# Spreading the adaLN modulation matmuls through each head of the first group's attention loop on the tensor engine

A Trainium2 kernel in raw Bass, reviewed for correctness before it was run.

## The reference

~~~python
import math
import jax, jax.numpy as jnp
from jax import lax
import numpy as np
D_MODEL = 1024
BATCH = 1
SEQ = 256
DEPTH = 1
DEC_BATCH = 1
DEC_SEQ = 512
PAST_LEN = 128
POOL_WINDOWS = (2, 4, 8, 16)
N_POOL_GROUPS = 4
POOL_GROUP_DIM = D_MODEL // 8
POOL_DIM = N_POOL_GROUPS * POOL_GROUP_DIM
N_ATT_HEADS = 8
ATT_HEAD_DIM = D_MODEL // (2 * N_ATT_HEADS)
ATT_V_DIM = 2 * ATT_HEAD_DIM
ATT_DIM = N_ATT_HEADS * ATT_V_DIM
QKV_DIM = 3 * ATT_DIM
IN_DIM = POOL_DIM + QKV_DIM
ROPE_THETA = 10000.0
Q_BLOCK = 128
N_BRANCHES = 2
PEER_HEADS = 8
PEER_KEYS = 128
PEER_EXPERTS = PEER_KEYS * PEER_KEYS
PEER_TOPK = 16
PEER_KEY_DIM = 128
PEER_HALF = PEER_KEY_DIM // 2
TOKEN_CHUNK = 128
NORM_EPS = 1e-6
kernel_name = "hybrid_pool_diffattn_peer_encoder"
def _rmsnorm(x, g):
    xf = x.astype(jnp.float32)
    y = xf * lax.rsqrt(jnp.mean(xf * xf, axis=-1, keepdims=True) + NORM_EPS)
    return (y * g.astype(jnp.float32)).astype(x.dtype)
def _rope_tables(S, dtype):
    inv_freq = 1.0 / (ROPE_THETA ** (jnp.arange(0, ATT_HEAD_DIM, 2, dtype=jnp.float32) / ATT_HEAD_DIM))
    ang = jnp.arange(S, dtype=jnp.float32)[:, None] * inv_freq[None, :]
    ang = jnp.concatenate([ang, ang], axis=-1)[:, None, :]
    return jnp.cos(ang).astype(dtype), jnp.sin(ang).astype(dtype)
def _apply_rope(t, cos, sin):
    t1, t2 = jnp.split(t, 2, axis=-1)
    return t * cos + jnp.concatenate([-t2, t1], axis=-1) * sin
def _multiscale_pool(p, pool_w, pool_scale):
    B, S, _ = p.shape
    pg = p.reshape(B, S, N_POOL_GROUPS, POOL_GROUP_DIM)
    csum = jnp.cumsum(pg.astype(jnp.float32), axis=1)
    csum = jnp.concatenate([jnp.zeros_like(csum[:, :1]), csum], axis=1)
    pos = jnp.arange(S, dtype=jnp.int32)[None, :]
    win = jnp.asarray(POOL_WINDOWS, dtype=jnp.int32)[:, None]
    lo = jnp.clip(pos - win // 2, 0, S)
    hi = jnp.clip(pos + win - win // 2, 0, S)
    gidx = jnp.arange(N_POOL_GROUPS, dtype=jnp.int32)[:, None]
    wsum = csum[:, hi, gidx] - csum[:, lo, gidx]
    cnt = (hi - lo).astype(jnp.float32)[None, :, :, None]
    mean = jnp.transpose(wsum / cnt, (0, 2, 1, 3)).astype(p.dtype)
    mixed = jnp.einsum('bsgc,gce->bsge', mean - pg, pool_w)
    return mixed.reshape(B, S, POOL_DIM) * pool_scale
def _diff_attention(qkv, cos, sin, lam, g_sub, lam_init):
    B, S, _ = qkv.shape
    q, k, v = jnp.split(qkv, 3, axis=-1)
    q = _apply_rope(q.reshape(B, S, 2 * N_ATT_HEADS, ATT_HEAD_DIM), cos, sin)
    k = _apply_rope(k.reshape(B, S, 2 * N_ATT_HEADS, ATT_HEAD_DIM), cos, sin)
    v = v.reshape(B, S, N_ATT_HEADS, ATT_V_DIM)
    nb = S // Q_BLOCK
    qb = jnp.transpose(q.reshape(B, nb, Q_BLOCK, 2 * N_ATT_HEADS, ATT_HEAD_DIM), (1, 0, 2, 3, 4))
    scale = ATT_HEAD_DIM ** -0.5
    def block(q_blk):
        s = jnp.einsum('bqhd,bkhd->bhqk', q_blk, k).astype(jnp.float32) * scale
        pr = jax.nn.softmax(s, axis=-1).reshape(B, N_ATT_HEADS, 2, Q_BLOCK, S)
        a = pr[:, :, 0] - lam * pr[:, :, 1]
        return jnp.einsum('bhqk,bkhe->bqhe', a.astype(v.dtype), v)
    o = lax.map(block, qb)
    o = jnp.transpose(o, (1, 0, 2, 3, 4)).reshape(B, S, N_ATT_HEADS, ATT_V_DIM)
    o = _rmsnorm(o, g_sub) * (1.0 - lam_init)
    return o.reshape(B, S, ATT_DIM)
def _peer(h, w_q, keys, u_tab, v_tab):
    B, S, D = h.shape
    hc = h.reshape(-1, TOKEN_CHUNK, D)
    def chunk(xc):
        q = (xc @ w_q).reshape(TOKEN_CHUNK, PEER_HEADS, 2, PEER_HALF)
        s = jnp.einsum('thpd,hpnd->thpn', q, keys).astype(jnp.float32)
        top_s, top_i = lax.top_k(s, PEER_TOPK)
        cand = top_s[:, :, 0, :, None] + top_s[:, :, 1, None, :]
        best_s, best_j = lax.top_k(cand.reshape(TOKEN_CHUNK, PEER_HEADS, PEER_TOPK * PEER_TOPK), PEER_TOPK)
        i1 = jnp.take_along_axis(top_i[:, :, 0], best_j // PEER_TOPK, axis=-1)
        i2 = jnp.take_along_axis(top_i[:, :, 1], best_j % PEER_TOPK, axis=-1)
        expert = i1 * PEER_KEYS + i2
        g = jax.nn.softmax(best_s, axis=-1)
        u = jnp.take(u_tab, expert, axis=0)
        act = jax.nn.gelu(jnp.einsum('thkd,td->thk', u, xc).astype(jnp.float32), approximate=False) * g
        vv = jnp.take(v_tab, expert, axis=0)
        return jnp.einsum('thk,thkd->td', act.astype(vv.dtype), vv)
    return lax.map(chunk, hc).reshape(B, S, D)
def _trunk(x, c, w_ada, b_ada, g_norm1, w_in, pool_w, pool_scale, w_pool_out,
           lam_q1, lam_k1, lam_q2, lam_k2, g_sub, w_att_out, w_gate, b_gate, w_out,
           g_norm2, w_peer_q, peer_keys, peer_u, peer_v, g_final):
    B, S, D = x.shape
    cos, sin = _rope_tables(S, x.dtype)
    for l in range(DEPTH):
        lam_init = 0.8 - 0.6 * math.exp(-0.3 * l)
        mod = jax.nn.silu(c) @ w_ada[l] + b_ada[l]
        sh1, sc1, gt1, sh2, sc2, gt2 = [m[:, None, :] for m in jnp.split(mod, 6, axis=-1)]
        h = _rmsnorm(x, g_norm1[l]) * (1 + sc1) + sh1
        proj = h @ w_in[l]
        y_pool = _multiscale_pool(proj[..., :POOL_DIM], pool_w[l], pool_scale[l]) @ w_pool_out[l]
        lam = (jnp.exp(jnp.sum(lam_q1[l].astype(jnp.float32) * lam_k1[l].astype(jnp.float32)))
               - jnp.exp(jnp.sum(lam_q2[l].astype(jnp.float32) * lam_k2[l].astype(jnp.float32)))
               + lam_init)
        y_att = _diff_attention(proj[..., POOL_DIM:], cos, sin, lam, g_sub[l], lam_init) @ w_att_out[l]
        gates = jax.nn.sigmoid(h @ w_gate[l] + b_gate[l])
        g_pool, g_att = jnp.split(gates, N_BRANCHES, axis=-1)
        x = x + gt1 * ((g_pool * y_pool + g_att * y_att) @ w_out[l])
        h2 = _rmsnorm(x, g_norm2[l]) * (1 + sc2) + sh2
        x = x + gt2 * _peer(h2, w_peer_q[l], peer_keys[l], peer_u[l], peer_v[l])
    return _rmsnorm(x, g_final)
def setup_inputs(seed: int = 0) -> dict:
    key = jax.random.key(seed)
    ks = jax.random.split(key, 32)
    f32 = jnp.float32
    nrm = lambda k, shape, s: jax.random.normal(k, shape, dtype=f32) * s
    L, D = DEPTH, D_MODEL
    return {
        "x_prompt": nrm(ks[0], (BATCH, SEQ, D), 1.0),
        "x_sample": nrm(ks[1], (DEC_BATCH, DEC_SEQ, D), 1.0),
        "c_prompt": nrm(ks[2], (BATCH, D), 1.0),
        "c_sample": nrm(ks[3], (DEC_BATCH, D), 1.0),
        "w_ada": nrm(ks[4], (L, D, 6 * D), D ** -0.5),
        "b_ada": nrm(ks[5], (L, 6 * D), 0.02),
        "g_norm1": 1.0 + nrm(ks[6], (L, D), 0.02),
        "w_in": nrm(ks[7], (L, D, IN_DIM), D ** -0.5),
        "pool_w": nrm(ks[8], (L, N_POOL_GROUPS, POOL_GROUP_DIM, POOL_GROUP_DIM), POOL_GROUP_DIM ** -0.5),
        "pool_scale": 1.0 + nrm(ks[9], (L, POOL_DIM), 0.1),
        "w_pool_out": nrm(ks[10], (L, POOL_DIM, D), POOL_DIM ** -0.5),
        "lam_q1": nrm(ks[11], (L, ATT_HEAD_DIM), 0.1),
        "lam_k1": nrm(ks[12], (L, ATT_HEAD_DIM), 0.1),
        "lam_q2": nrm(ks[13], (L, ATT_HEAD_DIM), 0.1),
        "lam_k2": nrm(ks[14], (L, ATT_HEAD_DIM), 0.1),
        "g_sub": 1.0 + nrm(ks[15], (L, ATT_V_DIM), 0.02),
        "w_att_out": nrm(ks[16], (L, ATT_DIM, D), ATT_DIM ** -0.5),
        "w_gate": nrm(ks[17], (L, D, N_BRANCHES * D), D ** -0.5),
        "b_gate": nrm(ks[18], (L, N_BRANCHES * D), 0.02),
        "w_out": nrm(ks[19], (L, D, D), D ** -0.5),
        "g_norm2": 1.0 + nrm(ks[20], (L, D), 0.02),
        "w_peer_q": nrm(ks[21], (L, D, PEER_HEADS * PEER_KEY_DIM), D ** -0.5),
        "peer_keys": nrm(ks[22], (L, PEER_HEADS, 2, PEER_KEYS, PEER_HALF), PEER_HALF ** -0.5),
        "peer_u": nrm(ks[23], (L, PEER_EXPERTS, D), D ** -0.5),
        "peer_v": nrm(ks[24], (L, PEER_EXPERTS, D), PEER_HEADS ** -0.5),
        "g_final": 1.0 + nrm(ks[25], (D,), 0.02),
    }
def reference(x_prompt, x_sample, c_prompt, c_sample, w_ada, b_ada, g_norm1, w_in, pool_w,
              pool_scale, w_pool_out, lam_q1, lam_k1, lam_q2, lam_k2, g_sub, w_att_out,
              w_gate, b_gate, w_out, g_norm2, w_peer_q, peer_keys, peer_u, peer_v, g_final):
    y_prompt = _trunk(x_prompt, c_prompt, w_ada, b_ada, g_norm1, w_in, pool_w, pool_scale,
                      w_pool_out, lam_q1, lam_k1, lam_q2, lam_k2, g_sub, w_att_out, w_gate,
                      b_gate, w_out, g_norm2, w_peer_q, peer_keys, peer_u, peer_v, g_final)
    y_sample = _trunk(x_sample, c_sample, w_ada, b_ada, g_norm1, w_in, pool_w, pool_scale,
                      w_pool_out, lam_q1, lam_k1, lam_q2, lam_k2, g_sub, w_att_out, w_gate,
                      b_gate, w_out, g_norm2, w_peer_q, peer_keys, peer_u, peer_v, g_final)
    return (y_prompt, y_sample)
_drawn_inputs = setup_inputs
def setup_inputs(seed=0):
    import zlib
    import numpy as np
    out = dict(_drawn_inputs(seed))
    spreads = {}
    factors = {'g_norm1': 3.728,
     'lam_k1': 3.525,
     'lam_q2': 3.7,
     'lam_k2': 4.762,
     'g_sub': 15.879,
     'b_gate': 7.79,
     'g_norm2': 9.541,
     'g_final': 7.405}
    for name, (base, spread) in spreads.items():
        noise = np.random.default_rng([zlib.crc32(name.encode()), seed]).standard_normal(out[name].shape)
        drawn = base * np.exp(spread * noise) if base else spread * noise
        out[name] = __import__('jax').numpy.asarray(drawn.astype(out[name].dtype))
    for name, factor in factors.items():
        out[name] = (out[name] * factor).astype(out[name].dtype)
    return out
~~~

## The kernel before

This version passed the check below.

Parts that the change does not touch are left out, as marked.

~~~python
from contextlib import ExitStack
import numpy as np
import concourse.bass as bass
from concourse import mybir
F32 = mybir.dt.float32
F32R = mybir.dt.float32r
U32 = mybir.dt.uint32
ALU = mybir.AluOpType
ACT = mybir.ActivationFunctionType
AX = mybir.AxisListType
P = 128
D = 1024
KC = D // P
HEADS = 8
HALF = 64
TOPK = 16
SEQS = (256, 512)
SMAX = max(SEQS)
EPS = 1e-6
LAM_INIT = 0.2
WINDOWS = (2, 4, 8, 16)
PAD = 8
LROW = SMAX + 2 * PAD
TOK = 256
PASSES = sum(SEQS) // TOK
STAGE = 64
QUARTERS = TOK // STAGE
EARLY = 8
TILE = KC * P
UNIT = 4 * TILE
UNITS_ADA = 12
ADA_FIRST = 4
UNITS_GROUP = 21
SPLIT_TILES = 4 + 3 * HEADS + 2 * KC
Z_SEARCHES = 3 * (KC // 2 - 1) + 1
ARENA = 26240
NEG = -3.0e38
C_ID, C_ONE, C_ROT, C_IOTA, C_EDGE, C_N = 0, 128, 256, 384, 512, 512 + 4 * 16
V_G1, V_G2, V_BADA, V_BGATE, V_PSC, V_GSUB, V_C, V_LAM, V_N = 0, 8, 16, 64, 80, 84, 85, 101, 101 + 4 * 64
def after(eng, sem, n):
    if isinstance(n, int) and n <= 0:
        return
    eng.wait_ge(sem, n)
def build(nc, consts, params, rope, keys, pool_w, g_final, x_t, weights, table, outs):
    with ExitStack() as ctx:
        def sb(name, shape, dt=F32):
            return ctx.enter_context(nc.sbuf_tensor(name, shape, dt))
        def sem(name):
            return ctx.enter_context(nc.semaphore(name))
        def scratch(name, *shape):
            return nc.dram_tensor(name, shape, F32, kind="Internal").ap()
# ... lines 52 to 76 left out
        def trunk_sb(name, shape, dt=F32):
            return trunk_memory.enter_context(nc.sbuf_tensor(name, shape, dt))
# ... lines 79 to 112 left out
        amix_t = lay(4, SMAX)
        spare = (ovar[:, :, SEQS[0]:SEQS[0] + 2 * P], obuf[:, :, SEQS[0]:SEQS[0] + 2 * P])
        base_topk = 2 * KC * SMAX
        place[0] = base_topk
# ... lines 117 to 139 left out
        ps = ctx.enter_context(nc.psum_tensor("ps", [P, 8, 512], F32))
# ... lines 141 to 143 left out
        unit_in = [sem("unit_in0"), sem("unit_in1")]
        silu_a, silu_b, ada_in, ada_done, mod_ready = (
            sem("silu_a"), sem("silu_b"), sem("ada_in"), sem("ada_done"), sem("mod_ready"))
        lam_dot, lam_exp = sem("lam_dot"), sem("lam_exp")
        sq_ready, sq_summed, var_ready, rstd_ready, norm_done = (
# ... lines 149 to 182 left out
        STEPS = TOK // 4
# ... lines 184 to 208 left out
        zbanks = ((0, 2, 1, 3), (7, 4, 5, 6))
        ubase = [ADA_FIRST + g * UNITS_GROUP for g in range(2)]
        qbase = [0, HEADS * SEQS[0] // P]
        group_of = (0, 1, 1)
        tbase = [0, SEQS[0] // P]
        @block.sync
        def _(sp):
# ... lines 216 to 223 left out
            for g, S in enumerate(SEQS):
                if g:
                    all_done(sp)
                if g == 0:
                    sp.dma_start(hbuf[:, :, 0:S], x_t[g]).then_inc(group_in, 16)
                    for u in range(2, ADA_FIRST):
                        sp.wait_ge(ada_done, u - 1)
                        load_unit(weights[u], u % 2)
                sp.dma_start(cossin[:, :, 0:S], rope[:, :, 0:S]).then_inc(group_in, 16)
                sp.dma_start(poolw, pool_w).then_inc(group_in, 16)
                b = ubase[g]
                def load(n, used, count):
                    sp.wait_ge(used, count)
                    load_unit(weights[UNITS_ADA + n], (b + n) % 2)
                load(0, ada_done, ADA_FIRST - 1)
                load(1, ada_done, ADA_FIRST)
                load(2, p_done, 4 * g + 4)
                with sp.Fori(1, HEADS // 2) as i:
# ... lines 242 to 262 left out
                    sp.dma_start(h2_dram[g + n], obuf[:, :, n * TOK:(n + 1) * TOK]).then_inc(h2_stored, 16)
                if g + 1 < len(SEQS):
                    sp.wait_ge(x1_copied, tbase[g] + S // P)
                    sp.dma_start(hbuf[:, :, 0:SEQS[g + 1]], x_t[g + 1]).then_inc(group_in, 16)
                sp.wait_ge(gt2_copied, g + 1)
                sp.dma_start(gt2_dram[g], gt2row).then_inc(gt2_stored, 16)
                for h in range(HEADS):
                    sp.wait_ge(keyed_copied, 8 * g + h + 1)
                    dst = score_dram.rearrange("(t h) p n -> h p t n", h=HEADS)[h, :, tbase[g]:tbase[g] + S // P, :]
                    sp.dma_start(dst, sc[:, h % 2, 0:2 * S].rearrange("p (t n) -> p t n", n=2 * P)
                                 ).then_inc(scores_stored[h % 2], 16)
                for j in range(2):
                    sp.wait_ge(x1_stored[j], 16 * (tbase[g] + S // P) // 2)
                    sp.wait_ge(scores_stored[j], 64 * (g + 1))
                sp.wait_ge(h2_stored, 16 * (g + S // TOK))
                sp.wait_ge(gt2_stored, 16 * (g + 1))
            all_done(sp)
            sp.dma_start(f_gf[:], g_final).then_inc(fin_in, 16)
            sp.dma_start(f_y[:].rearrange("p a n -> p (a n)"),
                         h2_dram[0].rearrange("p k t -> p (k t)")).then_inc(h_in, 16)
            def load_tile(n, i, t):
                k = 4 * i + (t + P * n)
                after(sp, u_lo_ready, k - 3)
                after(sp, v_lo_ready, k - 3)
                sp.dma_start(raw[:, t, :], table[bass.ds(4 * i + t, 1)].rearrange("a p n -> (a p) n")
                             ).then_inc(raw_in[t], 16)
            def load_gates(n, i, pair):
                k = 4 * i + (2 * pair + P * n)
                after(sp, coef_ready, k - 2)
                src = gate_dram[n, :, :, bass.ds(4 * i + 2 * pair, 2), :].rearrange("q p j s -> p q (j s)")
                sp.dma_start(gate_in[:, pair].rearrange("p q j s -> p q (j s)"), src).then_inc(gate_loaded[pair], 16)
            def store_y(n):
                for j in range(2):
                    sp.wait_ge(y_final, 2 * n + j + 1)
                    r = (n - group_of[n]) * TOK + j * P
                    sp.dma_start(outs[group_of[n]][0, r:r + P, :], f_y[:, j, :]).then_inc(y_stored, 16)
                sp.wait_ge(y_stored, 32 * (n + 1))
            for n in range(PASSES):
                nxt = n + 1 if n + 1 < PASSES else None
                def body(i, searching):
                    for t in range(4):
                        if searching and t == 2:
                            load_scores(sp, nxt, i)
                        load_tile(n, i, t)
                        if t % 2 == 0:
                            load_gates(n, i, t // 2)
                for t in range(4):
                    load_tile(n, 0, t)
                sp.wait_ge(gates_stored[0], 32 * (n + 1))
                sp.wait_ge(gates_stored[1], 32 * n + 16)
                sp.wait_ge(gates_early, 16 * (n + 1))
                for pair in range(2):
                    load_gates(n, 0, pair)
                if nxt is not None:
                    load_scores(sp, nxt, 0)
                body(1, nxt is not None)
                sp.wait_ge(gates_stored[1], 32 * (n + 1))
                if n:
                    store_y(n - 1)
                sp.dma_start(f_gt2[:], gt2_dram[group_of[n]]).then_inc(fin_in, 16)
                for j in range(2):
                    sp.dma_start(f_x1[:, j, :], x1_dram[2 * n + j]).then_inc(fin_in, 16)
                if nxt is not None:
                    if n == 0:
                        sp.wait_ge(h_lo_ready, 1)
                    sp.dma_start(f_y[:].rearrange("p a n -> p (a n)"),
                                 h2_dram[nxt].rearrange("p k t -> p (k t)")).then_inc(h_in, 16)
                    with sp.Fori(2, 16) as i:
                        body(i, True)
                    with sp.Fori(16, 32) as i:
                        body(i, False)
                else:
                    with sp.Fori(2, 32) as i:
                        body(i, False)
            store_y(PASSES - 1)
        @block.tensor
        def _(pe):
            mm = nc.tensor.matmul
            pe.wait_ge(consts_in, 32)
            pe.wait_ge(silu_b, 1)
            def modulation(bank, u, tile):
                for i in range(4):
                    for k in range(KC):
                        last = mm(ps[:, bank, bass.ds(8 * u + 2 * i, 2)], tile(i)[:, k, :], silu_c[:, k, :],
                                  start=(k == 0), stop=(k == KC - 1))
                last.then_inc(ada_done, 1)
            for u in range(ADA_FIRST):
                unit_landed(pe, u)
                modulation(0, u, lambda i: wtile(u, i))
            for g, S in enumerate(SEQS):
                B = S // P
                b = ubase[g]
                if g:
                    all_done(pe)
                def sum_squares(n0):
                    for c in range(KC):
                        pe.wait_ge(sq_ready, n0 + c + 1)
                        mm(ps[:, 2, 0:S], ones, sq[:, c % 2, 0:S], start=(c == 0),
                           stop=(c == KC - 1)).then_inc(sq_summed, 1)
                def product(bank, w, src, n=KC, normed=False):
                    for k in range(n):
                        if normed:
                            pe.wait_ge(norm_done, KC * g + k + 1)
                        last = mm(ps[:, bank, 0:S], w[:, k, :], src[:, k, 0:S], start=(k == 0), stop=(k == n - 1))
                    return last
                def split_product(bank, tile, k0=0, k1=KC, normed=False):
                    n, j = tile
                    if k0 == 0:
                        pe.wait_ge(w_lo_ready, n + (SPLIT_TILES * g + 1))
                    for k in range(k0, k1):
                        if normed:
                            pe.wait_ge(n_split, KC * g + k + 1)
                        wh, wl = (w[:, j, k * P:(k + 1) * P] for w in (w_hi, w_lo))
                        xh, xl = n_hi[:, k, 0:S], n_lo[:, k, 0:S]
                        for x, (a, c) in enumerate(((wh, xh), (wh, xl), (wl, xh))):
                            last = mm(ps[:, bank, 0:S], a, c, start=k == 0 and x == 0,
                                      stop=k == KC - 1 and x == 2, skip_group_check=True)
                    return last
                def gate_tile(c, m):
                    return 4 + 3 * HEADS + 2 * c + m, 2 if isinstance(c, int) and (c, m) == (1, 0) else m
                nsq = 2 * KC * g
                pe.wait_ge(group_in, 48 * (g + 1))
                sum_squares(nsq)
                for c in range(4):
                    n = 4 * g + c
                    if c >= 2:
                        pe.wait_ge(p_copied, n - 1)
                    split_product(c % 2, (c, 1 + c % 2), normed=c == 0).then_inc(p_done, 1)
                pe.wait_ge(p_copied, 4 * g + 4)
                def mix_groups(c):
                    n = 4 * g + c
                    pe.wait_ge(pool_diff, n + 1)
                    if c:
                        pe.wait_ge(mix_copied, n)
                    mm(ps[:, 7, 0:S], poolw[:, c, :], pdif[:, c, 0:S], start=True, stop=True).then_inc(mix_done, 1)
                def sum_head(m):
                    pe.wait_ge(o_squared, m + 1)
                    after(pe, o_var, m)
                    mm(ps[:, 6, 0:S], ones, sq[:, 0, 0:S], start=True, stop=True).then_inc(o_summed, 1)
                def head(h, par_, do_proj, do_att):
                    hg = 8 * g + h
                    q0 = qbase[g] + (h - 1) * B
                    def scores(j):
                        if j == 0:
                            for x in "qk":
                                after(pe, roped[x], hg)
                        after(pe, expd_ready, q0 + j)
                        o = 1 - par_
                        for m in range(2):
                            r = slice(HALF * m, HALF * m + HALF)
                            last = mm(ps[:, 3 + m, 0:S], qk[r, o, 0, j * P:(j + 1) * P], qk[r, o, 1, 0:S],
                                      start=True, stop=True)
                        last.then_inc(scored, 1)
                    def turn(j):
                        pe.wait_ge(mixed, q0 + j + 1)
                        after(pe, turned_copied, q0 + j)
                        for kb in range(B):
                            last = nc.tensor.transpose(ps[:, 5, kb * P:(kb + 1) * P],
                                                       amix[:, j % 2, kb * P:(kb + 1) * P], ident)
                        last.then_inc(turned, 1)
                    def project(x, i, bank, free_sem=None, free_n=0, part=(0, 1)):
                        after(pe, free_sem, free_n)
                        n, j = 3 * h + (4 + i), i
                        if x != "v":
                            last = split_product(bank, (n, j), int(part[0] * KC), int(part[1] * KC))
                        else:
                            if part[0] == 0:
                                pe.wait_ge(w_lo_ready, n + (SPLIT_TILES * g + 1))
                            for t in range(int(part[0] * B), int(part[1] * B)):
                                for k in range(KC):
                                    wh, wl = (w[:, j, k * P:(k + 1) * P] for w in (w_hi, w_lo))
                                    xh, xl = (y[:, k, t * P:(t + 1) * P] for y in (n_hi, n_lo))
                                    for y, (a, c) in enumerate(((xh, wh), (xh, wl), (xl, wh))):
                                        last = mm(ps[:, bank, t * P:(t + 1) * P], a, c, start=k == 0 and y == 0,
                                                  stop=k == KC - 1 and y == 2, skip_group_check=True)
                        if part[1] == 1:
                            last.then_inc(proj[x], 1)
                    def gate_part(j, m, part):
                        last = split_product(zbanks[j][m], gate_tile(j, m), *part)
                        if part[1] == KC:
                            last.then_inc(gate_done, 1)
                    def rotate(x, i):
                        pe.wait_ge(copied[x], hg + 1)
                        if x == "k":
                            pe.wait_ge(roped["q"], hg + 1)
                        else:
                            after(pe, roped["k"], hg)
                        mm(ps[:, 2, 0:S], rot, qkraw[:, i, 0:S], start=True, stop=True).then_inc(rotated[x], 1)
                    if do_att:
                        scores(0)
                    if do_proj:
                        project("q", 0, 0, copied["v"], hg, part=(0, 0.75))
                    else:
                        if g == 0:
                            pe.wait_ge(mod_ready, 2)
                        mix_groups(0)
                        pe.wait_ge(copied["v"], 8 * g + HEADS)
                        gate_part(0, 0, (0, 4))
                        mix_groups(1)
                        gate_part(0, 0, (4, 8))
                    if do_att:
                        if not isinstance(h, int) or h >= 2:
                            sum_head(hg - 2)
                        scores(1)
                        turn(0)
                    if do_proj:
                        project("q", 0, 0, part=(0.75, 1))
                        project("k", 1, 1, o_copied, hg - 1, part=(0, 0.5))
                    else:
                        mix_groups(2)
                        pe.wait_ge(roped["k"], 8 * g + HEADS)
                        gate_part(0, 1, (0, 4))
                        mix_groups(3)
                        gate_part(0, 1, (4, 8))
                    if do_att:
                        if B > 2:
                            scores(2)
                        turn(1)
                    if do_proj:
                        rotate("q", 0)
                        project("k", 1, 1, part=(0.5, 1))
                        project("v", 2, 0, copied["q"], hg + 1, part=(0, 1 / B))
                    else:
                        pe.wait_ge(mix_copied, 4 * g + 4)
                        gate_part(1, 0, (0, 8))
                    if do_att and B > 2:
                        scores(3)
                        turn(2)
                    if do_proj:
                        rotate("k", 1)
                        if B > 2:
                            project("v", 2, 0, part=(1 / B, 3 / B))
                    if do_att and B > 2:
                        turn(3)
                    if do_proj:
                        project("v", 2, 0, part=(1 - 1 / B, 1))
                    if do_att:
                        pe.wait_ge(turned_copied, q0 + B)
                        pe.wait_ge(copied["v"], hg)
                        if do_proj:
                            pe.wait_ge(copied["k"], hg + 1)
                        for kb in range(B):
                            last = mm(ps[:, 1, 0:S], vh[:, 1 - par_, kb * P:(kb + 1) * P],
                                      amix_t[:, kb, 0:S], start=(kb == 0), stop=(kb == B - 1))
                        last.then_inc(pv_done, 1)
                    if do_proj and g == 0:
                        pe.wait_ge(ada_in, 64 * h + 64)
                        modulation(7, ADA_FIRST + h, lambda i: spare[i // 2][:, :, (i % 2) * P:(i % 2 + 1) * P])
                head(0, 0, True, False)
                head(1, 1, True, True)
                with pe.Fori(0, HEADS // 2 - 1) as i:
                    head(2 * i + 2, 0, True, True)
                    head(2 * i + 3, 1, True, True)
                head(HEADS, 0, False, True)
                sum_head(8 * g + HEADS - 1)
                def z_product(j, m):
                    return product(zbanks[j][m], wtile(b + 9 + j, m), (obuf, pdif)[m - 2], 4 if m == 3 else KC)
                unit_landed(pe, b + 9)
                z_product(0, 3)
                split_product(zbanks[1][1], gate_tile(1, 1)).then_inc(gate_done, 1)
                unit_landed(pe, b + 10)
                pe.wait_ge(o_var, 8 * g + 8)
                z_product(1, 3)
                pe.wait_ge(o_normed, 8 * g + 8)
                for j in range(2):
                    z_product(j, 2).then_inc(z_done, 1)
                with pe.Fori(1, KC // 2) as i:
                    for j in range(2):
                        c = 2 * i + j
                        pe.wait_ge(unit_in[(b + 9 + j) % 2], 16 * i + 16 * ((b + 9 + j) // 2 + 1))
                        pe.wait_ge(z_ready, c + (8 * g - 1))
                        for m in range(2):
                            split_product(zbanks[j][m], gate_tile(c, m)).then_inc(gate_done, 1)
                        z_product(j, 2)
                        z_product(j, 3).then_inc(z_done, 1)
                pe.wait_ge(z_ready, 8 * g + 8)
                for c in range(KC):
                    u = b + 17 + c // 4
                    if c % 4 == 0:
                        unit_landed(pe, u)
                    if c >= 2:
                        pe.wait_ge(x1_ready, 8 * g + c - 1)
                    product(c % 2, wtile(u, c % 4), zbuf).then_inc(out_done, 1)
                pe.wait_ge(x1_ready, 8 * g + 8)
                sum_squares(nsq + KC)
                for t in range(B):
                    after(pe, x1_copied, tbase[g] + t)
                    for k in range(KC):
                        last = nc.tensor.transpose(ps[:, 6 + k // 4, (k % 4) * P:(k % 4 + 1) * P],
                                                   hbuf[:, k, t * P:(t + 1) * P], ident)
                    last.then_inc(x1_turned, 1)
                pe.wait_ge(diag_ready, g + 1)
                pe.wait_ge(x1_copied, tbase[g] + B)
                for k in range(KC):
                    last = mm(ps[:, 6 + k // 4, (k % 4) * P:(k % 4 + 1) * P], ones, diag[:, k, :],
                              start=True, stop=True)
                last.then_inc(gt2_done, 1)
                pe.wait_ge(keys_in, 16 * (g + 1))
                def key_scores(h):
                    n = 8 * g + h
                    pe.wait_ge(pq_copied, n + 1)
                    if h >= 2:
                        pe.wait_ge(keyed_copied, n - 1)
                    for t in range(B):
                        bank = 2 + 2 * (h % 2) + t // 2
                        o = (t % 2) * 2 * P
                        last = mm(ps[:, bank, o:o + 2 * P], qh[:, h % 2, t * P:(t + 1) * P], keybd[:, h, :],
                                  start=True, stop=True)
                    last.then_inc(keyed, 1)
                for h in range(HEADS):
                    u = b + 19 + h // 4
                    if h % 4 == 0:
                        unit_landed(pe, u)
                    if h >= 2:
                        pe.wait_ge(pq_copied, 8 * g + h - 1)
                    product(h % 2, wtile(u, h % 4), obuf, normed=h == 0).then_inc(pq_done, 1)
                    if h:
                        key_scores(h - 1)
                key_scores(HEADS - 1)
            all_done(pe)
            def products(out, pairs, start, stop):
                for x, (a, b_) in enumerate(pairs):
                    last = mm(out, a, b_, start=start and x == 0, stop=stop and x == len(pairs) - 1,
                              skip_group_check=True)
                return last
            def score(k, t):
                pe.wait_ge(u_lo_ready, k + 1)
                after(pe, gelu_done, k - 1)
# ... lines 591 to 619 left out
            for n in range(-1, PASSES):
                nxt = n + 1 if n + 1 < PASSES else None
                def body(i, building=False, first=False):
                    for t in range(4):
                        k = 4 * i + (t + P * n)
                        if n >= 0:
                            score(k, t)
                        if n >= 0 and not (first and t == 0):
                            if first and t == 1:
                                after(pe, acc_read, n)
                            combine(k - 1, t + 3, start=first and t == 1)
                        if building:
                            gate_step(4 * i + (STEPS * (nxt - 1) + t), t, whole=n < 0)
# ... lines 633 to 655 left out
        def _(act):
            A = nc.scalar.activation
# ... lines 658 to 662 left out
            for g, S in enumerate(SEQS):
                B = S // P
# ... lines 665 to 699 left out
                def root_variance(x):
                    half = ovar[:, x * HEADS // 2:(x + 1) * HEADS // 2, 0:S]
                    act.wait_ge(o_var, 8 * g + (x + 1) * HEADS // 2)
                    A(half, half, ACT.Sqrt).then_inc(o_rstd, 1)
                def head(h, par_, do_proj, do_att):
                    hg = 8 * g + h
                    q0 = qbase[g] + (h - 1) * B
# ... lines 707 to 715 left out
                    def turned_out(j):
# ... lines 717 to 719 left out
                        nc.scalar.copy(amix_t[:, 0:B, j * P:(j + 1) * P],
                                       ps[:, 5, 0:S].rearrange("p (b n) -> p b n", n=P)).then_inc(turned_copied, 1)
                    def raw_out(x, i, bank):
                        act.wait_ge(proj[x], hg + 1)
                        if x == "v":
                            after(act, pv_done, hg - 1)
                            nc.scalar.copy(vh[:, par_, 0:S], ps[:, bank, 0:S]).then_inc(copied[x], 1)
                        else:
                            after(act, roped[x], hg)
                            nc.scalar.copy(qkraw[:, i, 0:S], ps[:, bank, 0:S]).then_inc(copied[x], 1)
                    def mix_out(c):
                        act.wait_ge(mix_done, 4 * g + c + 1)
                        A(pdif[:, c, 0:S], ps[:, 7, 0:S], ACT.Copy,
                          scale=par[:, V_PSC + c:V_PSC + c + 1]).then_inc(mix_copied, 1)
                    def split_next(h, par_, i):
                        split_weights(i, b + 1 + par_, i, later=(h - par_) // 2)
                    if do_proj and g == 0:
                        after(act, ada_done, h + ADA_FIRST)
                        src = weights[bass.ds(ADA_FIRST + h, 1)].rearrange("a p (x i k n) -> x (a p) i k n",
                                                                           x=2, i=2, k=KC)
                        for x in range(2):
                            for i in range(2):
                                act.dma_start(spare[x][:, :, i * P:(i + 1) * P], src[x, :, i]).then_inc(ada_in, 16)
                    if not do_proj:
                        split_weights(2, b + 10, 0)
                    elif do_att:
                        split_next(h, par_, 2)
                    if do_att:
                        expo(0)
                        if not do_proj:
                            mix_out(0)
                            mix_out(1)
                        turned_out(0)
                        expo(1)
                    if do_proj:
                        raw_out("q", 0, 0)
                        split_next(h + 1, 1 - par_, 0)
# ... lines 757 to 759 left out
                    if do_att:
                        turned_out(1)
                        if B > 2:
                            expo(2)
                    if do_proj:
                        raw_out("k", 1, 1)
                        split_next(h + 1, 1 - par_, 1)
# ... lines 767 to 769 left out
                    if do_att:
                        for j in range(2, B):
                            turned_out(j)
                            if j + 1 < B:
                                expo(j + 1)
                    if do_proj:
                        raw_out("v", 2, 0)
                    else:
# ... lines 778 to 818 left out
                for c in range(KC):
                    if c % 2 == 0 and c // 2 < B:
                        x1_out(c // 2)
                    shift(1, obuf, c)
                act.wait_ge(gt2_done, g + 1)
                nc.scalar.copy(gt2row.rearrange("p (a n) -> p a n", a=2), ps[:, 6:8, :]).then_inc(gt2_copied, 1)
                for h in range(HEADS + 1):
# ... lines 826 to 830 left out
                    if h:
                        m = h - 1
                        act.wait_ge(keyed, 8 * g + h)
                        if m >= 2:
                            act.wait_ge(scores_stored[m % 2], 16 * (4 * g + m // 2))
                        bank = 2 + 2 * (m % 2)
                        nc.scalar.copy(sc[:, m % 2, 0:2 * S].rearrange("p (a n) -> p a n", n=512),
                                       ps[:, bank:bank + S // 256, :]).then_inc(keyed_copied, 1)
            all_done(act)
            copy = nc.scalar.copy
# ... lines 841 to 866 left out
            for n in range(-1, PASSES):
# ... lines 868 to 880 left out
                def staging_free(q):
                    Q = 4 * nxt + q
# ... lines 883 to 886 left out
                def body(i, q=None, first=False, opens=False, last=False):
                    for t in range(4):
                        k = 4 * i + (t + P * n)
                        behind = n >= 0 and not (first and t == 0)
                        if behind:
                            gelu(k - 1, t + 3)
                        if q is not None:
                            if t:
                                if opens and t == 1:
                                    staging_free(q)
                                copy_gates(i, q, t - 1)
# ... lines 898 to 904 left out
                        if n >= 0:
                            if not (last and t == 3):
                                split_u(k + 1, i, n, t + 1)
                            split_v(k, t)
                        if first:
                            if t == 1:
                                act.dma_start(gate_dram[n, QUARTERS - 1, :, EARLY:, :], staged[:, 1, EARLY:, :]
                                              ).then_inc(gates_stored[1], 16)
                            if n and t:
                                norm_y(n - 1, t)
                if n >= 0:
# ... lines 916 to 949 left out
        def _(dve):
            V = nc.vector
# ... lines 952 to 1011 left out
            ts(gsub[:], par[:, V_GSUB:V_GSUB + 1], 1.0 - LAM_INIT, None, ALU.mult)
            def finish_mod(bank, c0, c1, n, v):
                tt(mod[:, c0:c1, :], ps[:, bank, 2 * c0:2 * c1].rearrange("p (c g) -> p c g", g=2),
                   par[:, V_BADA + c0:V_BADA + c1].unsqueeze(2).broadcast_to((P, c1 - c0, 2)),
                   ALU.add).then_inc(mod_ready, 1)
                dve.drain()
                for g in range(2):
                    stt(out=scl[:, g, n, :], in0=mod[:, 24 * n + 8:24 * n + 16, g], scalar=1.0,
                        in1=par[:, v:v + 8], op0=ALU.add, op1=ALU.mult)
            dve.wait_ge(ada_done, ADA_FIRST)
            finish_mod(0, 0, 4 * ADA_FIRST, 0, V_G1)
            for g, S in enumerate(SEQS):
                B = S // P
# ... lines 1025 to 1045 left out
                def head_variance(m):
                    dve.wait_ge(o_summed, m + (8 * g + 1))
                    v = ovar[:, bass.ds(m, 1), 0:S].rearrange("p a s -> p (a s)")
                    inverse(v, ps[:, 6, 0:S], P).then_inc(o_var, 1)
                def head(h, par_, do_proj, do_att):
                    hg = 8 * g + h
                    q0 = qbase[g] + (h - 1) * B
# ... lines 1053 to 1079 left out
                    if do_att:
# ... lines 1081 to 1084 left out
                        if B > 2:
                            maxima(2)
                    if do_proj:
                        rope_("q", 0)
                    if do_att and B > 2:
                        mix(2)
                        maxima(3)
                    if do_proj:
                        rope_("k", 1)
                    if do_att:
# ... lines 1095 to 1103 left out
                if g == 0:
                    dve.wait_ge(ada_done, UNITS_ADA)
                    finish_mod(7, 4 * ADA_FIRST, 4 * UNITS_ADA, 1, V_G2)
                head(HEADS, 0, False, True)
                for h in range(HEADS):
# ... lines 1109 to 1188 left out
            for n in range(-1, PASSES):
                nxt = n + 1 if n + 1 < PASSES else None
                def body(i, searching=False, building=False, first=False, last=False):
                    for t in range(4):
                        k = 4 * i + (t + P * n)
                        tok = 16 * i + (4 * t - 256)
                        behind = n >= 0 and not (first and t == 0)
                        if behind:
                            coefficient(k - 1, 16 * i + (16 * (P // 4) * n + (16 if t else 0)), t + 3)
                        if building:
                            hot_keys(4 * i + (STEPS * (nxt - 1) + t), tok, t, whole=n < 0)
                        if behind:
                            split_coef(k - 1, t + 3)
                        if building and n >= 0:
                            hot_gates(tok, t)
                        if searching:
                            search(nxt, i, t)
                        if n >= 0 and not (last and t == 3):
                            split_u(k + 1, t + 1)
                        if first and n and t:
                            norm_y(n - 1, t)
                if n >= 0:
# ... lines 1211 to 1256 left out
        def _(pool):
            G = nc.gpsimd
            for g, S in enumerate(SEQS):
                if g:
                    all_done(pool)
                L = S + 2 * PAD
# ... lines 1263 to 1302 left out
                for c in range(KC):
                    for m in range(2):
                        lower(4 + 3 * HEADS + 2 * c + m, 2 if (c, m) == (1, 0) else m, b + 9 + c, m)
                    if g and c >= 2:
                        for x in range(1 + c % 2):
                            load_scores(pool, 0, 3 * (c // 2 - 1) + 1 + c % 2 + x)
# ... lines 1309 to 1337 left out
def shape_constants():
# ... lines 1339 to 1353 left out
    ang = np.arange(SMAX, dtype=np.float32)[None, :] * np.tile(inv, 4)[:, None]
    rope = np.stack([np.cos(ang), np.sin(ang)], axis=1).astype(np.float32)
    return c, rope
def kernel(**inputs):
# ... lines 1358 to 1360 left out
    f = np.float32
    def tiles(w):
        r, n = w.shape
        return w.reshape(r // P, P, n // P, P).transpose(2, 1, 0, 3)
    units = np.zeros((UNITS_ADA + UNITS_GROUP, P, 4, KC, P), f)
    units[:UNITS_ADA] = tiles(a["w_ada"][0]).reshape(UNITS_ADA, 4, P, KC, P).transpose(0, 2, 1, 3, 4)
    u = units[UNITS_ADA:]
    w_in = tiles(a["w_in"][0])
    gate, att, out_, peer = (tiles(a[k][0]) for k in ("w_gate", "w_att_out", "w_out", "w_peer_q"))
    po = tiles(a["w_pool_out"][0])
    for i in range(4):
        u[0][:, i] = w_in[i]
# ... lines 1373 to 1405 left out
    ap = {k: nc.dram_tensor(k, v.shape, mybir.dt.from_np(v.dtype), kind="ExternalInput").ap() for k, v in sent.items()}
    outs = [nc.dram_tensor("out_%d" % g, (1, S, D), F32, kind="ExternalOutput").ap() for g, S in enumerate(SEQS)]
# ... lines 1408 to 1412 left out
~~~

## The change

In the first sequence group, each head also computes one 512-column unit of the conditioning product `silu(c) @ w_ada`, from weights that the scalar queue loads into the idle halves of `ovar` and `obuf`. Before, the 32 small matmuls ran as one block after the head's value product. They are now cut into four tiles and placed at points where the tensor engine would otherwise wait for the softmax, rotary or copy-out work of other engines. The weights are awaited once, before tile 0, and completion is signalled once, on tile 3.

~~~diff
--- before.py
+++ after.py
@@ -339,14 +339,15 @@
         def _(pe):
             mm = nc.tensor.matmul
             pe.wait_ge(consts_in, 32)
             pe.wait_ge(silu_b, 1)
-            def modulation(bank, u, tile):
-                for i in range(4):
+            def modulation(bank, u, tile, tiles=range(4)):
+                for i in tiles:
                     for k in range(KC):
                         last = mm(ps[:, bank, bass.ds(8 * u + 2 * i, 2)], tile(i)[:, k, :], silu_c[:, k, :],
                                   start=(k == 0), stop=(k == KC - 1))
-                last.then_inc(ada_done, 1)
+                if i == 3:
+                    last.then_inc(ada_done, 1)
             for u in range(ADA_FIRST):
                 unit_landed(pe, u)
                 modulation(0, u, lambda i: wtile(u, i))
             for g, S in enumerate(SEQS):
@@ -447,8 +448,14 @@
                             pe.wait_ge(roped["q"], hg + 1)
                         else:
                             after(pe, roped["k"], hg)
                         mm(ps[:, 2, 0:S], rot, qkraw[:, i, 0:S], start=True, stop=True).then_inc(rotated[x], 1)
+                    def conditioning(*tiles):
+                        if g == 0 and do_proj:
+                            if tiles[0] == 0:
+                                pe.wait_ge(ada_in, 64 * h + 64)
+                            modulation(7, ADA_FIRST + h, lambda i: spare[i // 2][:, :, (i % 2) * P:(i % 2 + 1) * P],
+                                       tiles)
                     if do_att:
                         scores(0)
                     if do_proj:
                         project("q", 0, 0, copied["v"], hg, part=(0, 0.75))
@@ -476,13 +483,18 @@
                         gate_part(0, 1, (4, 8))
                     if do_att:
                         if B > 2:
                             scores(2)
+                        conditioning(0)
                         turn(1)
+                    else:
+                        conditioning(0)
+                    conditioning(1)
                     if do_proj:
                         rotate("q", 0)
                         project("k", 1, 1, part=(0.5, 1))
                         project("v", 2, 0, copied["q"], hg + 1, part=(0, 1 / B))
+                        conditioning(2)
                     else:
                         pe.wait_ge(mix_copied, 4 * g + 4)
                         gate_part(1, 0, (0, 8))
                     if do_att and B > 2:
@@ -495,8 +507,9 @@
                     if do_att and B > 2:
                         turn(3)
                     if do_proj:
                         project("v", 2, 0, part=(1 - 1 / B, 1))
+                        conditioning(3)
                     if do_att:
                         pe.wait_ge(turned_copied, q0 + B)
                         pe.wait_ge(copied["v"], hg)
                         if do_proj:
@@ -504,11 +517,8 @@
                         for kb in range(B):
                             last = mm(ps[:, 1, 0:S], vh[:, 1 - par_, kb * P:(kb + 1) * P],
                                       amix_t[:, kb, 0:S], start=(kb == 0), stop=(kb == B - 1))
                         last.then_inc(pv_done, 1)
-                    if do_proj and g == 0:
-                        pe.wait_ge(ada_in, 64 * h + 64)
-                        modulation(7, ADA_FIRST + h, lambda i: spare[i // 2][:, :, (i % 2) * P:(i % 2 + 1) * P])
                 head(0, 0, True, False)
                 head(1, 1, True, True)
                 with pe.Fori(0, HEADS // 2 - 1) as i:
                     head(2 * i + 2, 0, True, True)
~~~

## The check

The check is the build for the chip, then a run in the instruction-level simulator with its race detector on. The run must end, and the outputs must be finite and agree with the reference within bounds. The ways it can end:

A. it passes
B. a data race: two accesses to the same memory (SBUF, PSUM or DRAM) that nothing orders, a PSUM bank conflict among them
C. a semaphore race: a wait that different increments can meet, or an increment or clear that is not ordered with a wait and can change what the wait sees
D. deadlock or hang: instructions wait on each other for ever, whether the build finds the cycle, the simulator stops, or the run times out
E. NaN or inf turns up in an output or on the way
F. wrong values: finite, but they differ from the reference by more than the check allows
G. a read of memory that was never written or still holds another tile's data, or an access out of bounds
H. the build refuses the kernel: no space, an operand or instruction that the hardware rules do not allow, or a check of the builder such as low-precision accumulation
I. the chip stops the program with an error

## The review, before the run

**Increment counts.** `modulation` now signals only under `if i == 3`. The opening calls use `range(4)`, so they end with i = 3 and give four increments. Each projecting head calls `conditioning(0)`, `(1)`, `(2)`, `(3)` exactly once.
- Head 0 takes the `else: conditioning(0)` arm. Heads 1 to 7 take the arm before `turn(1)`.
- Tiles 1 to 3 are reached in both cases.
- Head 8 and all of group 1 are silenced by `if g == 0 and do_proj`.
- The total is 4 + 8 = 12 = `UNITS_ADA`, which is what the vector engine awaits before `finish_mod(7, ...)`.

**Weights in `spare`.** The scalar queue issues four DMAs per head, 64 in all. The PE waits `64 * h + 64` before tile 0, so all four have landed; tiles 1 to 3 follow in program order. The next load waits `after(act, ada_done, h + ADA_FIRST)`. For head h that is the increment on tile 3 of head h-1, and the earlier tiles finish before it because the Trainium skill ("TensorE: Matmul & The Clock Gate") has matmuls complete in program order. No later load can help meet an earlier `ada_in` wait.

**Deadlock.** The PE now stalls on `ada_in` in mid-head.
- The DMAs are the first thing the scalar engine does in head h, before `expo(0)` and `raw_out`.
- To get there it must finish head h-1, whose last visible step, `raw_out("v", 2, 0)`, waits on `proj["v"]`, and see `ada_done >= h + 4`. Both come from PE head h-1.
- Nothing shown in scalar head h-1 needs the PE beyond `conditioning(0)` of head h.
- In head 0 the threshold is 4, already met by the opening units.

**PSUM bank 7.** Columns are `8*u + 2*i` with u = 4..11, so 32 to 95, and `finish_mod` reads exactly that range.
- Every tile is a complete start-to-stop group of eight matmuls with nothing inside it.
- Groups left open around it are `project("q")` and `project("v")` in bank 0 and `project("k")` in bank 1. By the Trainium skill ("PSUM — Partial Sum Buffer") a start clears bits only in its own bank, so those partial sums survive.
- Scores use banks 3 and 4, rotation 2, turn 5 and `sum_head` 6.
- `mix_groups` first touches bank 7 in head 8, after `mod_ready >= 2`.

**Lost ordering, the least trusted place.** `ada_done` used to follow the value product of head h-1; it now precedes it. Scalar head h therefore no longer learns from this semaphore that `vh`, `amix_t` and bank 1 are free.
- `vh[:, par_]` is guarded by `after(act, pv_done, hg - 1)`, which covers the product in head h-1 that read that parity.
- `amix_t` is written after the transposes of head h, which the PE issues after the earlier product. The exact wait in `turned_out` is in omitted lines.
- Slot 2 of the split weights is rewritten after `raw_out("v")` has seen `proj["v"]`.
- Group 1 runs the same head code with no modulation at all and passed, so these orders do not rest on `ada_done`.

**Vector side.** `finish_mod` may start before the last value product. It writes `mod` columns 16 to 47 and `scl[..., 1, ...]`, which the attention heads shown do not read.

**Indices and scoping.** The lambda's `i` and the loop's `i` in `modulation` are Python integers, separate from the `Fori` variable. `h` is captured per call, and the expressions `64 * h + 64` and `8 * u + 2 * i` existed before. The dynamic offsets are unchanged in number, so register pressure should hardly move.

**Numerics.** Each output keeps its operands and summation order, so the values are identical.

Chances: A 92%, B 2%, C 1%, D 2%, E 0.5%, F 1%, G 0.5%, H 0.5%, I 0.5%.

Forecast: A

## The result

The version passed the check.

## Which parts matter

Each of these was run through the same check:

- the change without its part at lines 348 to 348 (from `last.then_inc(ada_done, 1)`) of the kernel before: failed with a data race ("RaceCondition: Single-core race (core 0) / WRITE(arena) without proper synchronization with prior op READ(arena) which is PE instruction #355, but this WRITE is only synchronized with PE instructions through #354. The current op is SDMA packets on HWDGE queue of Activation (qActDynamicHW) engines 0,1,2,3,4,5,6,7,8,9,10,11,12,13,14,15 (#7 on engine 0). / Prior Instruction I-1160 :  PE Matmult out=[dt.float32@ps_set+3622:[[4096, 128], [1, 2]]] in=[dt.float32@silu_c_set:[[16, 128], [1, 2]], dt.float32@arena_set+4480:[[26240, 128], [1, 128]]] start_tensor_ca")
- the change without its part at lines 499 to 510 (from `if do_att:`) of the kernel before: passed the check

## Why

The riskiest place is the reuse of `spare`. The scalar queue reloads these buffers for each head, and the PE now reads them at four separate points in the head. The reload waits `after(act, ada_done, h + ADA_FIRST)`. For head 1 the threshold is 5, and the four opening units already give 4, so the next increment of `ada_done` releases the load. It must therefore come from the last reader. `if i == 3:` over `last.then_inc(ada_done, 1)` puts it there.

The run without that line shows the slip. Every `modulation` call then signals, so head 0's tile 0 brings `ada_done` to 5 while three tiles are still to be read. The check failed with a data race between a write of `arena` from the Activation queue and a PE read.

The printed operands name the read:
- The output `ps_set+3622` is 7 * 512 + 38, which is bank 7, column 38.
- Column 38 is 8 * 4 + 2 * 3, so u = 4 and i = 3: head 0's tile 3.
- `silu_c_set` carries no offset, so this is its first matmul, k = 0.

The message says the write is ordered only after PE instructions through #354, and the read is #355. This fits the code. The last step shown of a projecting scalar head is `raw_out("v", 2, 0)`, which waits on `proj["v"]`. The PE raises that on the last matmul of `project("v", 2, 0, part=(1 - 1 / B, 1))`, directly before `conditioning(3)`. So that wait protects tiles 0 to 2 and leaves tile 3 uncovered.

With the line in place, tile 3 is the last to read `spare` and carries the signal. Earlier tiles need no signal of their own, because matmuls complete in program order.

The other direction is the load before the read. `pe.wait_ge(ada_in, 64 * h + 64)` stands before tile 0 only. Each head issues four DMAs of 16, and the next four cannot be issued before tile 3's signal, so 64 per head means that head's four loads and no others. Dropping the wait or moving it after a tile would expose an unfinished load (not run).

PSUM holds because the split goes along `i`, not along `k`. Each tile is eight matmuls from `start` to `stop` on its own two columns of bank 7. A later `start` in that bank clears bits, not finished data. The accumulation still open at `conditioning(0)` and `conditioning(1)` is `project("k", 1, 1, ...)`, in bank 1.

The second run leaves out the part at lines 499 to 510. That omits `conditioning(3)` and keeps the old block after the value product. Tiles 0 to 2 are then computed early and all four again at the end, with `ada_done` after the value product. It passed. The early reads and bank-7 writes therefore caused no reported race there, but their values were overwritten, so it does not test those values. The full change does, and it passed.

In the full change `ada_done` precedes the value product instead of following it. The pass shows that nothing in this run needed the old order. Part of what may replace it, such as any waits in `turned_out`, is in omitted lines. Nothing shown measures whether the new placement saves time.

## On a chip

Tile 3's single signal covers tiles 0 to 2 on a chip because matmuls complete in program order, and the half-finished `project("k", ...)` survives because a start clears bits only in its own bank; both rest on the Trainium skill ("TensorE: Matmul & The Clock Gate" and "PSUM — Partial Sum Buffer"). That a load lands before its reads rests on the full-count `ada_in` wait, and that the reads end before the next load rests on the `ada_done` wait. No chip run is shown, so timing there stays open.

## The review in hindsight

The review was right, and its deciding step was the pairing of `h + ADA_FIRST` with "the increment on tile 3 of head h-1". The run that signals on every tile failed at exactly that buffer.

Two points were looser than they read. It listed "`project("q")` and `project("v")` in bank 0 and `project("k")` in bank 1" as groups left open around the tiles. The code order shows q finished by `project("q", 0, 0, part=(0.75, 1))` before `conditioning(0)`, and the parts of v split between whole column blocks, each closed over all `k`. Only k is open. The conclusion does not change.

It also argued that group 1 "runs the same head code with no modulation at all and passed". Group 1 has B = 4 and group 0 has B = 2, so the schedules differ under `if B > 2`. That supports the claim without proving it; the pass of the full version carries more weight.

## What to carry to other kernels

When one block of work is cut into pieces, find what its completion semaphore releases and, where the pieces complete in order on one engine, as matmuls on TensorE do, keep a single increment on the piece that reads the shared buffer last. Work out the threshold with numbers: here one early increment was enough to let the next load overwrite a tile still to be read. Cut PSUM work between complete start-to-stop groups, and list which accumulations are open at each new place and in which bank, because a start in the same bank and quadrants clears the bits of an open one. A neighbouring wait may cover some pieces and miss the last, as `proj["v"]` did here.
